# A change to a kernel

A Trainium2 kernel in raw Bass. Each change is traced through the code before it is run; then its result is given, and at the end why.

## The inputs

From the reference program:

~~~python
D_MODEL = 1024
BATCH = 1
SEQ = 512
DEPTH = 2
N_MIX_HEADS = 16
HEAD_DIM = D_MODEL // N_MIX_HEADS
N_HEADS_DIL = 6
DILATED_PAIRS = ((128, 1), (512, 4), (2048, 16))
N_HEADS_DIFF = 4
DIFF_QK_DIM = HEAD_DIM // 2
N_HEADS_SB = 6
D_MIX = (N_HEADS_DIL + N_HEADS_DIFF + N_HEADS_SB) * HEAD_DIM
IN_SIZES = (N_HEADS_DIL * HEAD_DIM,) * 3 + (N_HEADS_DIFF * 2 * DIFF_QK_DIM,) * 2 + (N_HEADS_DIFF * HEAD_DIM,) + (N_HEADS_SB * HEAD_DIM,) * 3
D_IN = sum(IN_SIZES)
D_FF = 2816
Q_BLOCK = 128
NORM_EPS = 1e-6
N_NORMS = 6
D_MIX_2 = D_MODEL
HG_WIDTH = D_MIX_2 // 2
HG_HEAD_DIM = 128
HG_HEADS = HG_WIDTH // HG_HEAD_DIM
HG_CHUNK = 64
NSA_WIDTH = D_MIX_2 - HG_WIDTH
NSA_HEAD_DIM = 64
NSA_HEADS = NSA_WIDTH // NSA_HEAD_DIM
NSA_KV_GROUPS = 2
NSA_HPG = NSA_HEADS // NSA_KV_GROUPS
CMP_BLOCK = 32
CMP_STRIDE = 16
CMP_HIDDEN = 128
SLC_BLOCK = 64
SLC_TOPK = 16
SLC_LOCAL = 2
WINDOW = 512
Q_BLOCK_2 = 64
N_BUCKETS = 32
MAX_DISTANCE = 128
ALPHA = (2.0 * DEPTH) ** 0.25
def setup_inputs(seed=0):
    out = dict(first_inputs(seed))
    for name, value in second_inputs(seed + 1).items():
        if name != "x":
            out[name + "_2"] = value
    return out
def setup_inputs(seed=0):
    import zlib
    import numpy as np
    out = dict(_drawn_inputs(seed))
    spreads = {}
    factors = {'diff_subln_gain': 3.321,
     'hg_lb_param_2': 4.544,
     'hg_norm_w_2': 8.0,
     'cmp_pos_k_2': 64.0,
     'cmp_pos_v_2': 47.011,
     'rel_bias_2': 8.0}
    for name, (base, spread) in spreads.items():
        noise = np.random.default_rng([zlib.crc32(name.encode()), seed]).standard_normal(out[name].shape)
        drawn = base * np.exp(spread * noise) if base else spread * noise
        out[name] = __import__('jax').numpy.asarray(drawn.astype(out[name].dtype))
    for name, factor in factors.items():
        out[name] = (out[name] * factor).astype(out[name].dtype)
    return out
~~~

## The kernel

This version passes the check below. Parts that the changes do not touch are left out, as marked.

~~~python
from contextlib import ExitStack
import math
import numpy as np
import concourse.bass as bass
from concourse import mybir
F32 = mybir.dt.float32
F32R = mybir.dt.float32r
BF16 = mybir.dt.bfloat16
ALU = mybir.AluOpType
ACT = mybir.ActivationFunctionType
AX_X = mybir.AxisListType.X
P = 128
S = 512
NT = S // P
D = 1024
KD = D // P
# ... lines 17 to 20 left out
WIDE = KD * P
# ... lines 22 to 29 left out
DH = 64
QA, KA, QB, KB, QC, KC = 0, 3, 6, 8, 10, 13
HG = 4
NSA = 8
LEVELS = 7
CMP_END = 31
NCMP = 31
VG = 280
# ... lines 38 to 40 left out
        self.tensor, self.width, self.at = tensor, width, 0
    def take(self, n):
        a = self.at
        self.at += n
        assert self.at <= self.width, (self.at, self.width)
        return self.tensor[:, a:self.at]
def triangle(a):
    return [0, 512, 896, 1152][a]
def build(nc, t):
    ctx = ExitStack()
    with ctx:
        bank = [ctx.enter_context(nc.psum_tensor(f"bank{i}", [P, 512], F32)) for i in range(8)]
        base = -(-nc.sbuf_base // 64) * 64
        def at(name, floats, shape, dt=F32):
# ... lines 55 to 59 left out
        hH = at("hH", 8192, [P, KD, S], F32R)
        hL = at("hL", 12288, [P, KD, S], F32R)
# ... lines 62 to 68 left out
        M = 27136
# ... lines 70 to 74 left out
        MW = ((nc.sbuf_usable_end - base) // 4 - M - S) // 16 * 16
# ... lines 76 to 79 left out
        mix = at("mix", M, [P, MW])
        projT = mix[:, 0:16 * S].rearrange("p (c s) -> p c s", c=16)
        nsem = {}
        def sem(name):
            nsem[name] = ctx.enter_context(nc.semaphore(name))
            return nsem[name]
# ... lines 86 to 96 left out
        o_hi = sem("o_hi")
# ... lines 98 to 116 left out
        s_ready = sem("s_ready")
        p_max = sem("p_max")
        p_exp = sem("p_exp")
        p_rec = sem("p_rec")
        p_norm = sem("p_norm")
        p_turn = sem("p_turn")
        p_back = sem("p_back")
        o_ready = sem("o_ready")
        o_taken = sem("o_taken")
# ... lines 126 to 136 left out
        d_rs = sem("d_rs")
        d_out = sem("d_out")
        y_done = sem("y_done")
        c_ready = sem("c_ready")
        w_in1 = sem("w_in1")
        win = sem("win")
        c_hid = sem("c_hid")
# ... lines 144 to 149 stand in the diff
        k_back = sem("k_back")
        suf_ready = sem("suf_ready")
        suf_exp = sem("suf_exp")
        kd_ready = sem("kd_ready")
        dec_ready = sem("dec_ready")
        dec_exp = sem("dec_exp")
        q_dec = sem("q_dec")
# ... lines 157 to 170 left out
        sc = Layout(work, 3072)
# ... lines 172 to 179 left out
        onesD, blk64, negL, ident, negones = (mats[:, i, :] for i in (MEAN, HEAD_MEAN, NEG_FROM, IDENT, NEG1))
        def slot_sem(eng, n, i=0, per=0):
            eng.wait_ge(slot_in[n % NSLOT], i * (16 * per // NSLOT) + 16 * (n // NSLOT + 1))
        def landed(eng, n, i=0, per=0):
# ... lines 184 to 189 left out
        def product(eng, out, n, c0, c1, hi, lo, first, last, per=0):
# ... lines 191 to 194 left out
        def load(eng, n, src, width, i=0, per=0):
# ... lines 196 to 214 left out
        def hi(eng, n, width=WIDE, i=0, per=0):
# ... lines 216 to 220 left out
            eng.activation(parts_of(n, per)[0][:, 0:width], ring[:, n % NSLOT, 0:width], ACT.Copy).then_inc(w_hi, 1)
        def lo(eng, n, width=WIDE, i=0, per=0):
# ... lines 223 to 226 left out
            eng.tensor_tensor(l[:, 0:width], ring[:, n % NSLOT, 0:width], h[:, 0:width],
                              ALU.subtract).then_inc(w_lo, 1)
# ... lines 229 to 235 left out
        def add_squares(eng, r, m, i=0, per=0):
# ... lines 237 to 245 left out
            eng.tensor_tensor(acc, acc, sq[:, m % 2, :], ALU.add).then_inc(sq_used, 1)
        def sum_x_squares(eng, p):
            eng.wait_ge(xsq_ready, 8 * p + 8)
            eng.tensor_reduce(acc, yT[:, :, :].rearrange("p c s -> p s c"), AX_X, ALU.add).then_inc(xsq_summed, 1)
        def pe_stat_out(eng, r):
# ... lines 251 to 253 left out
            eng.matmul(bank[6][:, :], onesD, sq[:, 1, :], start=False, stop=True,
                       skip_group_check=True).then_inc(stat_ready, 1)
        def pe_stat_in(eng, p, columns=False):
# ... lines 257 to 262 left out
        def act_root(eng, q, eps, on=6):
# ... lines 264 to 300 left out
        def dve_post(eng, q, n, g, h0=None, gains=None, b=None):
# ... lines 302 to 311 left out
        def pair_of(eng, n, h0, banks=(0, 2)):
            landed(eng, n + 1)
            for kc in range(KD):
                eng.wait_ge(h_ready, h0 + kc + 1)
                for u, out in enumerate(bank[b][:, :] for b in banks):
                    mm = product(eng, out, n + u, kc * P, (kc + 1) * P, hH[:, kc, :], hL[:, kc, :],
# ... lines 318 to 320 left out
        def pe_ffn(eng, c, n0, h0, free, stat=None):
            def slot(i, k, u, per=0):
                n = n0 + 2 * k + u
                landed(eng, n, i, 4)
                for kc in range(KD):
                    mm = product(eng, bank[k + 2 * u][:, :], n, kc * P, (kc + 1) * P,
# ... lines 327 to 342 left out
            def down(m, i=0, per=0, first=False):
                free(eng, m, i, per)
                kc = 0
                for s, tiles_ in enumerate(DOWN):
                    n = n1 + 3 * m + s
                    landed(eng, n, i, 3 * per)
                    for b in range(tiles_):
                        if first and kc in (0, KF - 2, KF - 1):
                            eng.wait_ge(g_free, KF * (c + 1) + 2 - (2, 1, 0)[(0, KF - 2, KF - 1).index(kc)])
                        mm = product(eng, bank[4 + m % 2][:, :], n, b * P, (b + 1) * P,
# ... lines 353 to 370 left out
        def act_y(eng, r, n1, per_tile, m, i=0, per=0):
# ... lines 372 to 374 left out
        def dve_y(eng, r, m, i=0, per=0):
# ... lines 376 to 384 left out
        def act_silu(eng, c, n0, stat=None):
# ... lines 386 to 467 left out
        def pe_proj_T(eng, n0, a, z, banks, h0=None, stat=None):
# ... lines 469 to 472 left out
            for j in range(j, z):
# ... lines 474 to 477 left out
                for kc in range(KD):
                    mm = product(eng, bank[banks[j % len(banks)]][:, :], n, kc * P, (kc + 1) * P,
# ... lines 480 to 501 left out
        def pe_proj_N(eng, n0, banks, w=512, per=(2, 2, 2, 2), taken=None):
# ... lines 503 to 518 left out
        def dve_proj_N(eng, n0, banks, dst, w=512, slots=4, scale=None):
# ... lines 520 to 527 left out
        sc = Layout(mix, MW)
        sc.take(16 * S)
        tab1 = sc.take(10 * S).rearrange("p (h s) -> p h s", h=10)
        PR = 8
# ... lines 532 to 537 left out
        diag = absz[:, 0:PR * P].rearrange("p (r n) -> p r n", r=PR)
# ... lines 539 to 568 left out
            def turn(u):
                h, i = units[u]
                ks = [k for k, (v, _) in enumerate(maps) if v == u]
                eng.wait_ge(p_norm, ks[-1] + 1)
                if u == 0:
                    eng.wait_ge(vp_free, 8)
                if u >= 2:
                    eng.wait_ge(p_back, u - 1)
                for j in range(i + 1):
                    for k in ks:
                        mm = eng.matmul(bank[3 + u % 2][:, j * P:(j + 1) * P], prob[k % PR][:, j * P:(j + 1) * P],
                                        diag[:, k % PR, :], start=(k == ks[0]), stop=(k == ks[-1]),
                                        skip_group_check=True)
                mm.then_inc(p_turn, 1)
            def pv(h):
                pair = h // 2
                eng.wait_ge(p_back, NT * (h + 1))
                if h % 2 == 0 and pair >= 2:
                    eng.wait_ge(o_taken, pair - 1)
                lo = (h % 2) * DH
                for j in range(NT):
                    mm = eng.matmul(bank[5 + 2 * (pair % 2)][lo:lo + DH, j * P:S],
                                    V1[:, j, h * DH:(h + 1) * DH], probT[:, h % 2, j, j * P:S],
                                    start=(j == 0), stop=(j == NT - 1), skip_group_check=True)
                mm.then_inc(o_ready, 1)
# ... lines 594 to 610 left out
            def post(u):
                h, i = units[u]
                for k, (v, which) in enumerate(maps):
                    if v != u:
                        continue
                    c = k % PR
                    eng.wait_ge(p_exp, k + 1)
                    eng.reciprocal(stat[:, 32 + c:33 + c], stat[:, 16 + c:17 + c]).then_inc(p_rec, 1)
                    eng.wait_ge(p_rec, k + 1)
                    eng.tensor_scalar(diag[:, c, :], ident, stat[:, 32 + c:33 + c], negcol if which else None,
                                      ALU.mult, *([ALU.mult] if which else [])).then_inc(p_norm, 1)
# ... lines 622 to 626 left out
            def take(pair):
                b = bank[5 + 2 * (pair % 2)][:, :]
                if pair < DIL // 2:
                    eng.wait_ge(o_hi, pair + 1)
                    eng.tensor_tensor(hL[:, pair, :], b, hH[:, pair, :], ALU.subtract).then_inc(o_taken, 1)
                else:
                    n = pair - DIL // 2
                    eng.wait_ge(d_rs, 2 * n + 2)
                    eng.scalar_tensor_tensor(dfull[:, n, :], b, subg, rs, ALU.mult, ALU.mult).then_inc(o_taken, 1)
# ... lines 636 to 659 left out
            def take(pair):
                eng.wait_ge(o_ready, 2 * pair + 2)
                b = bank[5 + 2 * (pair % 2)][:, :]
                if pair < DIL // 2:
                    eng.activation(hH[:, pair, :], b, ACT.Copy).then_inc(o_hi, 1)
                    return
                n = pair - DIL // 2
                eng.activation(dsq, b, ACT.Square).then_inc(d_sq, 1)
                eng.wait_ge(d_sum, n + 1)
                if n:
                    eng.wait_ge(o_taken, DIL // 2 + n)
                eng.activation(lnv, bank[6][:, :], ACT.Ln, bias=EPS_RMS).then_inc(d_rs, 1)
                eng.wait_ge(d_rs, 2 * n + 1)
                eng.activation(rs, lnv, ACT.Exp, scale=-0.5).then_inc(d_rs, 1)
# ... lines 674 to 723 left out
            def pv(h):
                eng.wait_ge(z_w, 4 * (h + 1))
                pair, lo = h // 2, (h % 2) * DH
                if h % 2 == 0 and pair >= 1:
                    eng.wait_ge(o_taken, 5 + pair)
                for a in range(NT):
                    mm = eng.matmul(bank[7][lo:lo + DH, a * P:S], V1[:, a, 640 + h * DH:640 + (h + 1) * DH],
                                    wts[:, h % 2, triangle(a):triangle(a) + (NT - a) * P],
                                    start=(a == 0), stop=(a == NT - 1), skip_group_check=True)
                mm.then_inc(z_pv, 1)
# ... lines 734 to 746 left out
            def take(pair):
                eng.wait_ge(o_hi, DIL // 2 + pair + 1)
                eng.tensor_tensor(hL[:, 5 + pair, :], bank[7][:, :], hH[:, 5 + pair, :],
                                  ALU.subtract).then_inc(o_taken, 1)
# ... lines 751 to 794 left out
            def take(pair):
                eng.wait_ge(z_pv, 2 * pair + 2)
                eng.activation(hH[:, 5 + pair, :], bank[7][:, :], ACT.Copy).then_inc(o_hi, 1)
# ... lines 798 to 805 left out
        def pe_out(eng, n0, free, made):
            def col(m):
                free(eng, m)
                landed(eng, n0 + m)
                for kc in range(KD):
                    if m == 0 and made[kc]:
                        eng.wait_ge(*made[kc])
                    mm = product(eng, bank[4 + m % 2][:, :], n0 + m, kc * P, (kc + 1) * P,
# ... lines 814 to 819 left out
        def start_layer(block):
# ... lines 821 to 828 left out
            def _(sp):
                clear(sp, 0)
            @block.scalar
            def _(act):
                clear(act, 1)
            @block.vector
            def _(dve):
                clear(dve, 2)
            @block.gpsimd
            def _(pool):
# ... lines 839 to 842 left out
        with nc.Block() as block:
            @block.sync
            def _(sp):
# ... lines 846 to 866 left out
            def _(pe):
# ... lines 868 to 877 left out
            def _(act):
# ... lines 879 to 884 left out
            def _(dve):
# ... lines 886 to 899 left out
            def _(pool):
# ... lines 901 to 913 left out
        with nc.Fori(0, DEPTH) as layer:
            with nc.Block() as block:
                @block.sync
                def _(sp):
# ... lines 918 to 932 left out
                def _(pe):
# ... lines 934 to 948 left out
                def _(act):
# ... lines 950 to 971 left out
                def _(dve):
# ... lines 973 to 1010 left out
                def _(pool):
# ... lines 1012 to 1022 left out
        HQ, HGT, NQ, KCM, VCM, KSL, KWI = 0, 4, 8, 12, 13, 14, 15
        yflat = yT[:, :, :].rearrange("p c s -> p (c s)")
        sc = Layout(mix, MW)
        sc.take(16 * S)
        forget_at = sc.at
        LF = sc.take(2048).rearrange("p (b n) -> p b n", b=NT)
        HV = sc.take(2048).rearrange("p (b n) -> p b n", b=NT)
        tab2 = mix[:, forget_at:forget_at + NSA * S].rearrange("p (h s) -> p h s", h=NSA)
# ... lines 1031 to 1033 left out
        posk, posv, w2k, w2v = par[:, 0:32], par[:, 32:64], par[:, 64:128], par[:, 128:192]
# ... lines 1035 to 1037 left out
        vg = sc.take(NT * VG).rearrange("p (b n) -> p b n", b=NT)
        gate = sc.take(NT * 24).rearrange("p (b n) -> p b n", b=NT)
        chid = sc.take(128).rearrange("p (k n) -> p k n", k=2)
        kcmp = sc.take(32)
        vcmp = sc.take(128)
# ... lines 1043 to 1048 left out
        sc.at = both_at
# ... lines 1050 to 1056 left out
        ST = sc.take(512).rearrange("p (r s) -> p r s", r=4)
# ... lines 1058 to 1062 left out
        QI = yflat[:, 3584:4096].rearrange("p (r s) -> p r s", r=4)
# ... lines 1064 to 1091 left out
        def act_forget(eng, n):
# ... lines 1093 to 1117 left out
            elif n == 9:
                step(eng.activation(T1, T1, ACT.Ln, bias=1.0), f_act)
        def dve_windows(eng):
            eng.wait_ge(tp_free, 2)
            for dst, j, pos_ in ((winK, KCM, posk), (winV, VCM, posv)):
                for g in range(2):
                    lo = g * DH
                    src = projT[lo:lo + DH, j, :].rearrange("p (n i) -> p i n", i=16)
                    for odd in range(2):
                        out = dst[odd * DH:(odd + 1) * DH, :, g * NCMP:(g + 1) * NCMP]
                        for half in range(2):
                            at_pos = pos_[lo:lo + DH, 16 * half + odd:16 * half + odd + 15:2]
                            eng.tensor_tensor(out[:, 8 * half:8 * half + 8, :],
                                              src[:, odd:odd + 15:2, half:half + NCMP],
                                              at_pos.unsqueeze(2).broadcast_to([DH, 8, NCMP]),
                                              ALU.add).then_inc(win, 1)
        def pe_compress(eng):
            eng.wait_ge(w_in1, 32)
            eng.wait_ge(win, 16)
            eng.wait_ge(tp_free, 4)
            for kind, (w1, src) in enumerate(((w1k, winK), (w1v, winV))):
                for i in range(16):
                    mm = eng.matmul(bank[0][:, kind * 64:kind * 64 + 2 * NCMP], w1[:, i, :], src[:, i, :],
                                    start=(i == 0), stop=(i == 15), skip_group_check=True)
            mm.then_inc(c_hid, 1)
            eng.wait_ge(c_act, 1)
# ... lines 1144 to 1151 stand in the diff
            eng.wait_ge(c_hid, 1)
            eng.activation(chid[:, :, 0:2 * NCMP],
                           bank[0][:, 0:128].rearrange("p (k n) -> p k n", k=2)[:, :, 0:2 * NCMP],
                           ACT.Gelu_apprx_tanh).then_inc(c_act, 1)
# ... lines 1156 to 1162 stand in the diff
                for b in range(NT):
                    mm = eng.transpose(bank[2 + h][:, b * P:(b + 1) * P], kN[:, b, h * P:(h + 1) * P], ident)
                mm.then_inc(k_turn, 1)
            eng.wait_ge(f_dve, 11)
            for b in range(3):
                eng.matmul(bank[[6, 7, 0][b]][:, :], mats[:, AFTER, :], LF[:, b, :],
                           start=True, stop=True).then_inc(suf_ready, 1)
        def act_hgrn_keys(eng):
            for h in range(HG):
# ... lines 1172 to 1174 left out
                eng.activation(kT[:, h, :], bank[2 + h][:, :], ACT.Copy).then_inc(k_back, 1)
            for b in range(3):
                eng.wait_ge(suf_ready, b + 1)
                eng.activation(KDE[:, b, :], bank[[6, 7, 0][b]][:, :], ACT.Exp).then_inc(suf_exp, 1)
        def dve_hgrn_keys(eng):
            for b in range(3):
                eng.wait_ge(suf_exp, b + 1)
                eng.tensor_tensor(KDE[:, b, :], KDE[:, b, :], kN[:, b, :], ALU.mult).then_inc(kd_ready, 1)
        HU = HG * NT
        def pe_hgrn(eng):
# ... lines 1185 to 1187 left out
            def decays(u):
# ... lines 1189 to 1191 left out
                for half in range(2):
                    mm = eng.matmul(bank[half][:, :], LF[:, b, h * P:(h + 1) * P],
                                    span[:, half * 512:half * 512 + 512], start=True, stop=True)
                mm.then_inc(dec_ready, 1)
            def scores(u):
# ... lines 1197 to 1204 left out
                eng.matmul(bank[3][:, 3 * P:4 * P], kT[:, h, b * P:(b + 1) * P],
                           projT[:, HQ + h, b * P:(b + 1) * P], start=True, stop=True,
                           skip_group_check=True).then_inc(a_ready, 1)
# ... lines 1208 to 1216 left out
            def output(u):
# ... lines 1218 to 1222 left out
                mm = eng.matmul(o, HV[:, b, h * P:(h + 1) * P], scs[:, u % 2, :], start=True,
                                stop=(b == 0), skip_group_check=True)
                if b:
                    n = 3 * h + b - 1
                    eng.wait_ge(st_ready, n + 1)
                    mm = eng.matmul(o, ST[:, n % 4, :], QI[:, u % 4, :], start=False, stop=True,
                                    skip_group_check=True)
                mm.then_inc(ho_ready, 1)
# ... lines 1231 to 1243 left out
        def act_hgrn(eng):
            for u in range(HU + 4):
                if u < HU:
# ... lines 1247 to 1251 left out
                    for half in range(2):
                        eng.activation(E[:, u % 2, half * 512:half * 512 + 512], bank[half][:, :],
                                       ACT.Exp).then_inc(dec_exp, 1)
# ... lines 1255 to 1258 left out
                if u >= 4 and (u - 4) % NT == NT - 1:
                    h = (u - 4) // NT
                    eng.wait_ge(hsum, h + 1)
                    eng.activation(lnv, bank[6][:, :], ACT.Ln, bias=EPS_RMS, scale=D / P).then_inc(hrs, 1)
# ... lines 1263 to 1265 left out
                    eng.activation(rs, lnv, ACT.Exp, scale=-0.5).then_inc(hrs, 1)
        def dve_hgrn(eng):
            eng.wait_ge(k_back, 4)
            def queries(u):
# ... lines 1270 to 1276 left out
                eng.tensor_tensor(QR[:, u % 2, :, :], E[:, u % 2, 0:LEVELS * P].rearrange("p (l s) -> p l s", l=LEVELS),
                                  q.unsqueeze(1).broadcast_to([P, LEVELS, P]), ALU.mult).then_inc(q_dec, 1)
                eng.tensor_tensor(QI[:, u % 4, :], E[:, u % 2, LEVELS * P:8 * P], q, ALU.mult).then_inc(q_dec, 1)
            queries(0)
            for u in range(HU + 3):
                if u < HU:
# ... lines 1283 to 1288 left out
                    for half in range(2):
                        eng.tensor_tensor(AM[:, half * 512:half * 512 + 512], bank[2 + half][:, :],
                                          lmask[:, half * 512:half * 512 + 512], ALU.mult).then_inc(a_mask, 1)
                    if b < NT - 1:
# ... lines 1293 to 1298 left out
                        else:
                            eng.wait_ge(st_ready, n)
                            eng.scalar_tensor_tensor(ST[:, n % 4, :], ST[:, (n - 1) % 4, :],
                                                     E[:, u % 2, 1023:1024], bank[7][:, 0:P],
                                                     ALU.mult, ALU.add).then_inc(st_ready, 1)
# ... lines 1304 to 1306 left out
                    eng.tensor_reduce(scs[:, u % 2, :], AM.rearrange("p (l s) -> p s l", l=8), AX_X,
                                      ALU.add).then_inc(a_sum, 1)
                if u >= 3 and (u - 3) % NT == NT - 1:
# ... lines 1310 to 1313 left out
                    eng.scalar_tensor_tensor(tmp[:, h % 2, :], bank[4 + h % 2][:, :], gwcol, rs,
                                             ALU.mult, ALU.mult).then_inc(hout, 1)
        def pool_hgrn(eng):
            def keys(u):
# ... lines 1318 to 1321 left out
                eng.tensor_tensor(KL[:, u % 2, :, :], E[:, u % 2, 0:LEVELS * P].rearrange("p (l s) -> p l s", l=LEVELS),
                                  kT[:, h, b * P:(b + 1) * P].unsqueeze(1).broadcast_to([P, LEVELS, P]),
                                  ALU.mult).then_inc(k_dec, 1)
            def gated(h, part):
                full = projT[:, HGT + h, :]
                if part == 0:
                    eng.wait_ge(hout, h + 1)
                    eng.wait_ge(silu_g, 4)
                    eng.tensor_tensor(full, tmp[:, h % 2, :], full, ALU.mult).then_inc(hmix, 1)
                elif part == 1:
                    eng.wait_ge(hmix, 3 * h + 1)
                    eng.tensor_copy(hH[:, h, :], full).then_inc(hmix, 1)
                else:
                    eng.wait_ge(hmix, 3 * h + 2)
                    eng.tensor_tensor(hL[:, h, :], full, hH[:, h, :], ALU.subtract).then_inc(hmix, 1)
            eng.wait_ge(k_back, 4)
            for u in range(HU):
                keys(u)
                if u >= 7 and (u - 7) % NT < 3:
                    gated((u - 7) // NT, (u - 7) % NT)
            for u in range(HU, HU + 7):
# ... lines 1343 to 1412 stand in the diff
            eng.tensor_scalar(g2d, g2d, 1.0, None, ALU.add).then_inc(p_rec, 1)
            eng.wait_ge(p_rec, 1)
            eng.reciprocal(g2d, g2d).then_inc(p_rec, 1)
            eng.wait_ge(p_rec, 2)
# ... lines 1417 to 1488 stand in the diff
                x, y = xT[:, m, :], yT[:, m, :]
            else:
                x, y = (v[:, bass.ds(i * per + m, 1), :].rearrange("p a s -> p (a s)") for v in (xT, yT))
            eng.scalar_tensor_tensor(y, x, ALPHA, bank[4 + m % 2][:, :], ALU.mult, ALU.add).then_inc(y_done, 1)
        def add_output(eng, q, m, i=0, per=0):
            eng.wait_ge(y_done, i * per + (8 * q + m + 3))
# ... lines 1495 to 1499 left out
            eng.tensor_tensor(acc, acc, y, ALU.add).then_inc(acc_steps, 1)
        def pe_layer_norm(eng, q):
            eng.wait_ge(acc_steps, 8 * q + 8)
            eng.matmul(bank[6][:, :], onesD, acc, start=True, stop=True).then_inc(stat_ready, 1)
            for m in range(KD):
                eng.wait_ge(sq_ready, 8 * q + m + 1)
                eng.matmul(bank[7][:, :], onesD, sq[:, m % 2, :], start=(m == 0), stop=(m == KD - 1),
                           skip_group_check=True).then_inc(sq_used, 1)
        def dve_ln(eng, q, g, b, h0):
            eng.wait_ge(stat_ready, q + 1)
            for m in range(KD):
                eng.tensor_tensor(yT[:, m, :], yT[:, m, :], bank[6][:, :], ALU.subtract).then_inc(c_ready, 1)
            dve_post(eng, q, 8 * q, g, h0, b=b)
        def pool_ln(eng, q, b):
            for m in range(1, KD):
                eng.wait_ge(t_ready, 8 * q + m + 1)
                eng.tensor_scalar(xT[:, m, :], tmp[:, m % 2, :], b[:, m:m + 1], None, ALU.add).then_inc(x_ready, 1)
# ... lines 1517 to 1530 left out
        with nc.Fori(0, DEPTH) as layer:
            with nc.Block() as block:
                @block.sync
                def _(sp):
# ... lines 1535 to 1538 left out
                    sp.dma_start(mix[:, forget_at + 4096:forget_at + 6144], t["table2"]).then_inc(par_in, 16)
# ... lines 1540 to 1544 left out
                    for k, c in enumerate(VG_ROWS):
# ... lines 1546 to 1549 left out
                    sp.dma_start(tab2, t["bias"]).then_inc(tab_in, 16)
# ... lines 1551 to 1553 left out
                    slot_sem(sp, n_next2 + 3)
                @block.tensor
                def _(pe):
                    pe_proj_T(pe, n_in2 + 2, 2, 4, T_BANKS)
                    pe_proj_N(pe, n_in2 + 4, (1, 3, 4, 5))
                    pe_compress(pe)
                    pe_proj_T(pe, n_in2 + 8, 4, 16, T_BANKS)
# ... lines 1561 to 1570 stand in the diff
                    pe_nsa(pe)
                    pe_out(pe, n_out2, ln_free(0), [(hmix, 12), None, None, None]
                           + [(o_taken, 1 + pair) for pair in range(4)])
                    pe_layer_norm(pe, 0)
                    pe_ffn(pe, 0, n_ffn2, 8, ln_free(1))
                    pe_layer_norm(pe, 1)
                    pair_of(pe, n_next2, 16)
                @block.scalar
                def _(act):
                    act.preload_act_table_set(EXP_LN)
                    def place(j):
                        return KCM + j if j < 4 else j - 4
                    def scale(p):
                        return -DH ** -0.5 if NQ <= p < NQ + 4 else 1.0
                    act_proj_T(act, n_in2, 0, 4, place, scale, False)
# ... lines 1586 to 1588 left out
                    act_proj_T(act, n_in2 + 8, 4, 16, place, scale, True)
                    for h in range(HG):
                        act.activation(projT[:, HGT + h, :], projT[:, HGT + h, :], ACT.Silu).then_inc(silu_g, 1)
# ... lines 1592 to 1594 left out
                    act.activation(gate, vg[:, :, 256:280], ACT.Exp, scale=-1.0).then_inc(gate_ready, 1)
# ... lines 1596 to 1608 left out
                def _(dve):
# ... lines 1610 to 1635 left out
                def _(pool):
# ... lines 1637 to 1645 left out
        with nc.Block() as block:
            @block.sync
            def _(sp):
# ... lines 1649 to 1652 left out
def constants():
# ... lines 1654 to 1657 left out
    mult = np.where((dist >= 0) & (count > 0), count, 1)
# ... lines 1659 to 1671 left out
def columns(w):
    k, n = w.shape
    return w.reshape(k // P, P, n // P, P).transpose(2, 1, 0, 3).reshape(n // P, P, k)
def rows(w, width, per):
    k, n = w.shape
    return w.reshape(k // P // per, per, P, width).transpose(0, 2, 1, 3).reshape(-1, P, per * width)
# ... lines 1678 to 1725 left out
def constants_2():
# ... lines 1727 to 1742 left out
    return onehot, np.concatenate([span.reshape(P, -1), mask.reshape(P, -1)], 1)
def laid_out_2(a, w_in_2, hg_lb_param_2, hg_norm_w_2, cmp_pos_k_2, cmp_w1_k_2, cmp_w2_k_2, cmp_pos_v_2,
               cmp_w1_v_2, cmp_w2_v_2, rel_bias_2, w_out_2, ln1_g_2, ln1_b_2, w_ffn_gate_2,
# ... lines 1746 to 1749 left out
    a["one8"] = np.ones((1, NSA), np.float32)
    a["valid"] = (np.arange(P) >= CMP_END).astype(np.float32)[:, None]
    w8, w11, vg, w1, par = [], [], [], {"k": [], "v": []}, []
    ln = []
    order = [h * DH + g * 4 * DH + d for h in range(4) for g in range(2) for d in range(DH)]
    for l in range(DEPTH):
        c = np.cumsum([0, 512, 512, 512, 512, 512] + [128] * 6 + [24])
# ... lines 1757 to 1763 stand in the diff
        for kind, w in (("k", cmp_w1_k_2), ("v", cmp_w1_v_2)):
            w1[kind].append(w[l].reshape(16, 2, DH, P).transpose(1, 2, 0, 3).reshape(P, -1))
        pos = [np.concatenate([p[l].T] * 2, 0) for p in (cmp_pos_k_2, cmp_pos_v_2)]
        par.append(np.concatenate(pos + [cmp_w2_k_2[l], cmp_w2_v_2[l], hg_norm_w_2[l][:, None]], 1))
        ln.append(np.concatenate([by_partition(v[l]) for v in (ln1_g_2, ln1_b_2, ln2_g_2, ln2_b_2)], 1))
    a["w8_2"] = np.concatenate(w8).reshape(DEPTH, -1, P, WIDE)
    a["down_2"] = np.concatenate(w11).reshape(DEPTH, -1, P, WIDE)
    a["vg_2"] = np.stack(vg)
    a["w1k"], a["w1v"] = np.stack(w1["k"]), np.stack(w1["v"])
    a["par2"], a["ln2"] = np.stack(par), np.stack(ln)
    a["flags"] = np.broadcast_to(np.array([[[0, 0, -BIG, 0]], [[1, -1, 0, 0]]], np.float32), (DEPTH, P, 4))
    a["lbp"] = np.broadcast_to(hg_lb_param_2.reshape(1, 1, DEPTH * 512), (DEPTH, P, DEPTH * 512))
def kernel(**inputs):
# ... lines 1777 to 1782 left out
    t["spread"] = nc.dram_tensor("spread", (NSA, 640), F32).ap()
    t["bias"] = nc.dram_tensor("bias", (P, NSA, S), F32).ap()
# ... lines 1785 to 1789 left out
~~~

## The check

Each version is built for the chip and then run in the instruction-level simulator with its race detector on. The run must end, and the outputs must be finite and agree with the reference within bounds. A version can fail by a data race, a semaphore race, a deadlock, NaN or inf, wrong values, a read of memory that it has not written, or a refusal by the build. The simulator fills memory that was never written with NaN and refuses most reads of bytes that still belong to an earlier tile. The race detector takes semaphore waits and drains, with what follows from them, as order. Queue order serves between TensorE's matmuls and transposes, except in the row-tile case below; on another engine it does not order a compute instruction's write after an earlier compute instruction's read, whatever the distance. It also counts as data races, when nothing orders them, two engines on one PSUM bank and 32-partition quadrant, reads included; two matmuls from different row tiles of one tiling mode into one bank and quadrant; and two Pool instructions in which different Q7 cores both read or both write the same 16 partitions, the cores being counted from each operand's start partition. A wait on an engine's compute instruction covers its earlier compute instructions. Most reads of SBUF or PSUM bytes last written under another tensor's name are refused, padding included.

## Change 1, to the kernel above

~~~diff
--- before.py
+++ after.py
@@ -144,6 +144,11 @@
         c_act = sem("c_act")
         c_out = sem("c_out")
         c_done = sem("c_done")
+        c_norm = sem("c_norm")
+        c_zero = sem("c_zero")
+        c_half = sem("c_half")
+        c_turn = sem("c_turn")
+        c_back = sem("c_back")
         f_act = sem("f_act")
         f_dve = sem("f_dve")
         k_turn = sem("k_turn")
@@ -1144,8 +1149,9 @@
             for g in range(2):
                 eng.matmul(bank[6][g * DH:(g + 1) * DH, 0:NCMP], w2k, chid[:, 0, g * NCMP:(g + 1) * NCMP],
                            start=True, stop=True, skip_group_check=True)
-            for g in range(2):
-                mm = eng.matmul(bank[7][0:NCMP, g * DH:(g + 1) * DH], chid[:, 1, g * NCMP:(g + 1) * NCMP], w2v,
+            for r in range(4):
+                g = r % 2
+                mm = eng.matmul(bank[7][32 * r:32 * r + NCMP, 0:DH], chid[:, 1, g * NCMP:(g + 1) * NCMP], w2v,
                                 start=True, stop=True, skip_group_check=True)
             mm.then_inc(c_out, 1)
         def act_compress(eng):
@@ -1156,7 +1162,9 @@
         def dve_compress(eng):
             eng.wait_ge(c_out, 1)
             eng.tensor_copy(kcmp[:, 0:NCMP], bank[6][:, 0:NCMP]).then_inc(c_done, 1)
-            eng.tensor_copy(vcmp[0:NCMP, :], bank[7][0:NCMP, 0:128]).then_inc(c_done, 1)
+            for r in range(4):
+                rows_g = slice(32 * r, 32 * r + NCMP)
+                eng.tensor_copy(vcmp[rows_g, 0:DH], bank[7][rows_g, 0:DH]).then_inc(c_done, 1)
         def pe_hgrn_keys(eng):
             eng.wait_ge(f_act, 8)
             for h in range(HG):
@@ -1343,70 +1351,95 @@
                 if (u - 7) % NT < 3:
                     gated((u - 7) // NT, (u - 7) % NT)
         sc.at = both_at
-        p3 = [sc.take(3 * S).rearrange("p (w s) -> p w s", w=3) for _ in range(2)]
-        p3.append(mix[:, 0:3 * S].rearrange("p (w s) -> p w s", w=3))
-        diag = mix[:, 3 * S:3 * S + 6 * P].rearrange("p (r w s) -> p r w s", r=2, w=3)
+        pslot = [sc.take(4 * S).rearrange("p (w g s) -> p w g s", w=2, g=2) for _ in range(2)]
+        pslot.append(mix[:, 0:4 * S].rearrange("p (w g s) -> p w g s", w=2, g=2))
         probS = sc.take(4096)
-        probC = sc.take(1024).rearrange("p (r s) -> p r s", r=2)
+        probC = projT[:, KCM:KCM + 2, :]
+        pslot_c = sc.take(4 * P).rearrange("p (r m n) -> p r m n", r=2, m=2)
         st3 = sc.take(64)
+        least, sums, recip = ([st3[:, 6 * (3 * k + r):6 * (3 * k + r) + 6] for r in range(3)] for k in range(3))
         pT = [probS.rearrange("p (w j s) -> p w j s", w=2, j=NT), yflat.rearrange("p (w j s) -> p w j s", w=2, j=NT)]
-        NU = NSA * NT
+        NU = 4 * NT
+        CMP, SLC, WIN = range(3)
+        MADE = ((CMP, 0), (SLC, 1), (CMP, 1), (SLC, 0), (WIN, 1), (WIN, 0))
+        READ = ((SLC, 1), (CMP, 0), (CMP, 1), (SLC, 0), (WIN, 1), (WIN, 0))
+        WRITTEN = (2, 3, 3, 4, 5, 6)
+        FREED = (3, 1, 3, 4, 5, 6)
         def cw(i):
             return 8 * i + 7
+        def cmp_slot(u, g):
+            hp, i = divmod(u, NT)
+            at = 64 * (i % 2) + 32 * g
+            return pslot_c[:, hp % 2, i // 2, at:at + cw(i)]
+        def score_bank(w, g, m):
+            if w == CMP:
+                return bank[4][:, 64 * g:64 * g + m]
+            return bank[2 * (w - 1) + g][:, 0:m]
         def pe_nsa(eng):
             eng.wait_ge(hout, 4)
-            eng.wait_ge(c_done, 2)
+            eng.wait_ge(c_done, 5)
             def scores(u):
-                h, i = divmod(u, NT)
-                g, hp = divmod(h, 4)
-                lo = g * DH
-                q = projT[lo:lo + DH, NQ + hp, i * P:(i + 1) * P]
-                for w, (keys, n) in enumerate(((kcmp[lo:lo + DH, 0:cw(i)], cw(i)),
-                                               (projT[lo:lo + DH, KSL, 0:(i + 1) * P], (i + 1) * P),
-                                               (projT[lo:lo + DH, KWI, 0:(i + 1) * P], (i + 1) * P))):
+                hp, i = divmod(u, NT)
+                n = (i + 1) * P
+                for o, (w, g) in enumerate(MADE):
+                    lo = g * DH
+                    keys = (kcmp[lo:lo + DH, 0:cw(i)], projT[lo:lo + DH, KSL, 0:n], projT[lo:lo + DH, KWI, 0:n])[w]
                     if u:
-                        eng.wait_ge(p_max, 3 * u + w - 2)
-                    eng.matmul(bank[w][:, 0:n], q, keys, start=True, stop=True).then_inc(s_ready, 1)
-            def turn(u):
-                h, i = divmod(u, NT)
-                for w in range(3):
-                    eng.wait_ge(p_norm, 3 * u + w + 1)
-                    if u:
-                        eng.wait_ge(p_back, 3 * u + w - 2)
-                    if w == 0:
-                        mm = eng.matmul(bank[6][0:cw(i), 0:P], p3[u % 3][:, 0, 0:cw(i)], diag[:, u % 2, 0, :],
-                                        start=True, stop=True)
-                    else:
-                        for j in range(i + 1):
-                            mm = eng.matmul(bank[2 + w][:, j * P:(j + 1) * P],
-                                            p3[u % 3][:, w, j * P:(j + 1) * P], diag[:, u % 2, w, :],
-                                            start=True, stop=True, skip_group_check=True)
+                        eng.wait_ge(p_max, 6 * (u - 1) + FREED[o])
+                    if w == CMP and g == 1:
+                        eng.wait_ge(s_ready, 6 * u + 1)
+                    eng.matmul(score_bank(w, g, cw(i) if w == CMP else n), projT[lo:lo + DH, NQ + hp, i * P:(i + 1) * P],
+                               keys, start=True, stop=True).then_inc(s_ready, 1)
+            def turn(u, w):
+                i = u % NT
+                for g in range(2):
+                    eng.wait_ge(p_norm, 4 * u + 2 * (w - 1) + g + 1)
+                    if u or w == WIN:
+                        eng.wait_ge(p_back, 4 * u + 2 * (w - 2) + g + 1)
+                    for j in range(i + 1):
+                        mm = eng.transpose(bank[5 + g][:, j * P:(j + 1) * P], pslot[u % 3][:, w - 1, g, j * P:(j + 1) * P],
+                                           ident)
                     mm.then_inc(p_turn, 1)
-            def pv(h):
-                g, pair, lo = h // 4, h // 2, (h % 2) * DH
-                eng.wait_ge(p_back, 12 * (h + 1))
-                if h % 2 == 0 and pair >= 2:
-                    eng.wait_ge(o_taken, pair - 1)
-                o = bank[5 + 2 * (pair % 2)]
+            def turn_cmp(hp):
+                eng.wait_ge(c_norm, 4 * hp + 4)
+                if hp:
+                    eng.wait_ge(o_taken, hp)
+                for m in range(2):
+                    mm = eng.transpose(bank[7][:, m * P:(m + 1) * P], pslot_c[:, hp % 2, m, :], ident)
+                mm.then_inc(c_turn, 1)
+            def pv(hp):
+                eng.wait_ge(p_back, 16 * (hp + 1))
+                eng.wait_ge(c_back, hp + 1)
+                o = bank[7]
                 for w in range(2):
                     for j in range(NT):
-                        eng.matmul(o[lo:lo + DH, j * P:S], vg[:, j, w * P + g * DH:w * P + (g + 1) * DH],
-                                   pT[h % 2][:, w, j, j * P:S], start=(w == 0 and j == 0), stop=False,
-                                   skip_group_check=True)
-                for i in range(NT):
-                    mm = eng.matmul(o[lo:lo + DH, i * P:(i + 1) * P], vcmp[0:cw(i), g * DH:(g + 1) * DH],
-                                    probC[0:cw(i), h % 2, i * P:(i + 1) * P], start=False, stop=(i == NT - 1),
-                                    skip_group_check=True)
+                        for g in range(2):
+                            lo = g * DH
+                            eng.matmul(o[lo:lo + DH, j * P:S], vg[:, j, w * P + lo:w * P + lo + DH],
+                                       pT[g][:, w, j, j * P:S], start=(w == 0 and j == 0), stop=False,
+                                       skip_group_check=True)
+                for i in (0, 2, 1, 3):
+                    if i == 1:
+                        mm.then_inc(c_half, 1)
+                        eng.wait_ge(c_half, hp + 1)
+                    for g in range(2):
+                        lo, row = g * DH, 64 * (i % 2) + 32 * g
+                        mm = eng.matmul(o[lo:lo + DH, i * P:(i + 1) * P], vcmp[row:row + cw(i), 0:DH],
+                                        probC[row:row + cw(i), hp % 2, i // 2 * P:(i // 2 + 1) * P], start=False,
+                                        stop=(i == NT - 1), skip_group_check=True)
                 mm.then_inc(o_ready, 1)
             scores(0)
             scores(1)
-            for u in range(NU + 1):
+            for u in range(NU):
                 if u + 2 < NU:
                     scores(u + 2)
-                if u < NU:
-                    turn(u)
-                if u >= 1 and (u - 1) % NT == NT - 1:
-                    pv((u - 1) // NT)
+                turn(u, SLC)
+                if u and u % NT == 0:
+                    pv(u // NT - 1)
+                turn(u, WIN)
+                if u % NT == NT - 1:
+                    turn_cmp(u // NT)
+            pv(NSA // 2 - 1)
         def dve_gates(eng):
             eng.wait_ge(gate_ready, 1)
             g2d = gate.rearrange("p b n -> p (b n)")
@@ -1417,72 +1450,89 @@
             eng.tensor_scalar(gate[:, 0, 0:8], gate[:, 0, 0:8], valid, None, ALU.mult).then_inc(p_rec, 1)
             eng.wait_ge(p_rec, 3)
         def dve_nsa(eng):
-            rec = [3]
             eng.wait_ge(tab_in, 16)
-            for u in range(NU + 3):
-                if u >= 3 and (u - 3) % (2 * NT) == 2 * NT - 1:
-                    pair = (u - 3) // (2 * NT)
-                    eng.wait_ge(o_hi, pair + 1)
-                    eng.tensor_tensor(hL[:, HG + pair, :], bank[5 + 2 * (pair % 2)][:, :], hH[:, HG + pair, :],
-                                      ALU.subtract).then_inc(o_taken, 1)
+            eng.memset(pslot_c[:, :, :, :], 0.0).then_inc(c_zero, 1)
+            eng.wait_ge(c_zero, 1)
+            def post(u):
+                hp, i = divmod(u, NT)
+                n, r = (i + 1) * P, u % 3
+                eng.wait_ge(p_exp, 6 * u + 6)
+                eng.reciprocal(recip[r], sums[r]).then_inc(p_rec, 1)
+                eng.wait_ge(p_rec, 2 * u + 4)
+                eng.tensor_tensor(recip[r].rearrange("p (g w) -> p g w", g=2), recip[r].rearrange("p (g w) -> p g w", g=2),
+                                  gate[:, i, :].rearrange("p (w g h) -> p g w h", w=3, g=2)[:, :, :, hp],
+                                  ALU.mult).then_inc(p_rec, 1)
+                eng.wait_ge(p_rec, 2 * u + 5)
+                at = 64 * (i % 2)
+                both = pslot_c[:, hp % 2, i // 2, at:at + 64].rearrange("p (g n) -> p g n", g=2)[:, :, 0:cw(i)]
+                eng.tensor_tensor(both, both, recip[r].rearrange("p (g w) -> p g w", g=2)[:, :, 0:1]
+                                  .broadcast_to([P, 2, cw(i)]), ALU.mult).then_inc(c_norm, 1)
+                for w in (SLC, WIN):
+                    for g in range(2):
+                        mine = pslot[r][:, w - 1, g, 0:n]
+                        eng.tensor_scalar(mine, mine, recip[r][:, 3 * g + w:3 * g + w + 1], None,
+                                          ALU.mult).then_inc(p_norm, 1)
+            def back_cmp(hp):
+                eng.wait_ge(c_turn, hp + 1)
+                if hp >= 2:
+                    eng.wait_ge(o_ready, hp - 1)
+                eng.tensor_copy(probC[:, hp % 2, 0:2 * P], bank[7][:, 0:2 * P]).then_inc(c_back, 1)
+            def take(hp):
+                eng.wait_ge(o_hi, hp + 1)
+                eng.tensor_tensor(hL[:, HG + hp, :], bank[7][:, :], hH[:, HG + hp, :], ALU.subtract).then_inc(o_taken, 1)
+            for u in range(NU + 2):
+                if u >= 6 and (u - 2) % NT == 0:
+                    take((u - 2) // NT - 1)
                 if u < NU:
-                    h, i = divmod(u, NT)
-                    n = (i + 1) * P
+                    hp, i = divmod(u, NT)
+                    n, r = (i + 1) * P, u % 3
                     c0 = S - P - i * P + CMP_END
-                    for w in range(3):
-                        m = cw(i) if w == 0 else n
-                        bias = tab2[:, h, c0:c0 + 16 * (m - 1) + 1:16] if w == 0 else tab2[:, h, S - n:S]
-                        eng.wait_ge(s_ready, 3 * u + w + 1)
-                        if u >= 3:
-                            eng.wait_ge(p_turn, 3 * (u - 3) + w + 1)
-                        a = (u % 3) * 3 + w
-                        eng.tensor_tensor_reduce(p3[u % 3][:, w, 0:m], bank[w][:, 0:m], bias, 1.0, 3.0e38,
-                                                 ALU.add, ALU.min, st3[:, a:a + 1]).then_inc(p_max, 1)
+                    for o, (w, g) in enumerate(READ):
+                        h = hp + 4 * g
+                        m = cw(i) if w == CMP else n
+                        bias = tab2[:, h, c0:c0 + 16 * (m - 1) + 1:16] if w == CMP else tab2[:, h, S - n:S]
+                        out = cmp_slot(u, g) if w == CMP else pslot[r][:, w - 1, g, 0:m]
+                        eng.wait_ge(s_ready, 6 * u + WRITTEN[o])
+                        if w == CMP:
+                            if hp >= 2:
+                                eng.wait_ge(c_turn, hp - 1)
+                        elif u >= 3:
+                            eng.wait_ge(p_turn, 4 * (u - 3) + 2 * (w - 1) + g + 1)
+                        eng.tensor_tensor_reduce(out, score_bank(w, g, m), bias, 1.0, 3.0e38,
+                                                 ALU.add, ALU.min, least[r][:, 3 * g + w:3 * g + w + 1]).then_inc(p_max, 1)
+                if u >= 5 and (u - 1) % NT == 0:
+                    back_cmp((u - 1) // NT - 1)
                 if 1 <= u <= NU:
-                    v = u - 1
-                    h, i = divmod(v, NT)
-                    a = (v % 3) * 3
-                    eng.wait_ge(p_exp, 3 * v + 3)
-                    eng.reciprocal(st3[:, 32 + a:35 + a], st3[:, 16 + a:19 + a]).then_inc(p_rec, 1)
-                    eng.wait_ge(p_rec, rec[0] + 1)
-                    eng.tensor_tensor(st3[:, 48 + a:51 + a], st3[:, 32 + a:35 + a],
-                                      gate[:, i, h:h + 17:8], ALU.mult).then_inc(p_rec, 1)
-                    eng.wait_ge(p_rec, rec[0] + 2)
-                    rec[0] += 2
-                    if v >= 2:
-                        eng.wait_ge(p_turn, 3 * (v - 1))
-                    for w in range(3):
-                        eng.tensor_scalar(diag[:, v % 2, w, :], ident, st3[:, 48 + a + w:49 + a + w], None,
-                                          ALU.mult).then_inc(p_norm, 1)
+                    post(u - 1)
+            take(NSA // 2 - 1)
         def act_nsa(eng):
             def back(u):
-                h, i = divmod(u, NT)
-                if i == 0 and h >= 2:
-                    eng.wait_ge(o_ready, h - 1)
-                for w in range(3):
-                    eng.wait_ge(p_turn, 3 * u + w + 1)
-                    if w == 0:
-                        eng.activation(probC[0:cw(i), h % 2, i * P:(i + 1) * P], bank[6][0:cw(i), 0:P],
+                hp, i = divmod(u, NT)
+                for w in range(2):
+                    for g in range(2):
+                        eng.wait_ge(p_turn, 4 * u + 2 * w + g + 1)
+                        if i == 0 and hp and w == 0 and g == 0:
+                            eng.wait_ge(o_ready, hp)
+                        eng.activation(pT[g][:, w, 0:i + 1, i * P:(i + 1) * P],
+                                       bank[5 + g][:, 0:(i + 1) * P].rearrange("p (j s) -> p j s", j=i + 1),
                                        ACT.Copy).then_inc(p_back, 1)
-                    else:
-                        eng.activation(pT[h % 2][:, w - 1, 0:i + 1, i * P:(i + 1) * P],
-                                       bank[2 + w][:, 0:(i + 1) * P].rearrange("p (j s) -> p j s", j=i + 1),
-                                       ACT.Copy).then_inc(p_back, 1)
+            def take(hp):
+                eng.wait_ge(o_ready, hp + 1)
+                eng.activation(hH[:, HG + hp, :], bank[7][:, :], ACT.Copy).then_inc(o_hi, 1)
             for u in range(NU + 2):
                 if u < NU:
-                    i = u % NT
-                    for w in range(3):
-                        m = cw(i) if w == 0 else (i + 1) * P
-                        a = (u % 3) * 3 + w
-                        eng.wait_ge(p_max, 3 * u + w + 1)
-                        eng.activation(p3[u % 3][:, w, 0:m], p3[u % 3][:, w, 0:m], ACT.Exp, scale=-1.0,
-                                       bias=st3[:, a:a + 1], accum_out=st3[:, 16 + a:17 + a]).then_inc(p_exp, 1)
+                    i, r = u % NT, u % 3
+                    for o, (w, g) in enumerate(READ):
+                        m = cw(i) if w == CMP else (i + 1) * P
+                        p = cmp_slot(u, g) if w == CMP else pslot[r][:, w - 1, g, 0:m]
+                        k = 3 * g + w
+                        eng.wait_ge(p_max, 6 * u + o + 1)
+                        eng.activation(p, p, ACT.Exp, scale=-1.0, bias=least[r][:, k:k + 1],
+                                       accum_out=sums[r][:, k:k + 1]).then_inc(p_exp, 1)
                 if 1 <= u <= NU:
                     back(u - 1)
-                if u >= 2 and (u - 2) % (2 * NT) == 2 * NT - 1:
-                    pair = (u - 2) // (2 * NT)
-                    eng.wait_ge(o_ready, 2 * pair + 2)
-                    eng.activation(hH[:, HG + pair, :], bank[5 + 2 * (pair % 2)][:, :], ACT.Copy).then_inc(o_hi, 1)
+                if u >= 5 and (u - 1) % NT == 0:
+                    take((u - 1) // NT - 1)
         def dve_sum(eng, q, n1, per_tile, m, i=0, per=0):
             eng.wait_ge(slots_done, i * (per * per_tile) + (n1 + per_tile * (m + 1)))
             if per == 0:
@@ -1561,10 +1611,10 @@
                     pe.wait_ge(vp_free, 4)
                     pe_proj_N(pe, n_in2 + 20, (1, 3, 4, 5))
                     pe.wait_ge(tp_free, 16)
-                    pe.wait_ge(c_done, 2)
+                    pe.wait_ge(c_done, 5)
                     pe_proj_N(pe, n_vg, (6, 7, 0, 2), VG, VG_ROWS)
                     pe.wait_ge(vp_free, 12)
-                    pe.wait_ge(c_done, 2)
+                    pe.wait_ge(c_done, 5)
                     pe.wait_ge(par_in, 96)
                     pe_hgrn_keys(pe)
                     pe_hgrn(pe)
@@ -1757,7 +1807,7 @@
         hq, hf, hi, hg, nq, kc, vc, ks, vs, kw, vw, gt = (w_in_2[l][:, c[i]:c[i + 1]] for i in range(12))
         turned = np.concatenate([hq, hg, nq[:, order]], 1)
         w8 += [columns(np.concatenate([kc, vc, ks, kw], 1)), rows(hf, 512, 2), columns(turned),
-               rows(hi, 512, 2), columns(w_out_2[l]),
+               rows(hi, 512, 2), columns(np.concatenate([w_out_2[l][:512], w_out_2[l][512:][order]])),
                gate_up(w_ffn_gate_2[l], w_ffn_up_2[l])]
         vg.append(parts(np.concatenate([vs, vw, gt], 1).reshape(KD, P, VG), VG_ROWS, VG))
         w11.append(down(w_ffn_down_2[l]))
~~~

### Trace

1. The hunks, in order.
- Semaphores: adds c_norm, c_zero, c_half, c_turn, c_back.
- pe_compress: four 31x64 products into bank 7 at partitions 0/32/64/96, columns 0:64.
- dve_compress: four copies into vcmp, so c_done ends at 5.
- NSA buffers: pslot, probC in projT chunks 12 and 13, pslot_c, a repacked st3.
- pe_nsa: units are (hp, i) with both groups. Scores use banks 0-4, turns banks 5 and 6, compressed turn and output bank 7.
- dve_nsa and act_nsa: rewritten to match.
- Tensor block: c_done waits become 5.
- Host: rows 512: of w_out_2 are permuted by `order`.

2. Compress. r=0..3 gives g=0,1,0,1, lhsT 128x31, output partitions 32r..32r+30. The K=128 products use column tiles 32r, which are legal positions. c_out is on the last, so all four have ended. DVE writes vcmp rows 32r..32r+30, and 1+4=5 matches every printed c_done wait. pv reads `vcmp[row:row+cw(i), 0:DH]` with row 64*(i%2)+32g and cw 7, 15, 23, 31: all written, and row/32 mod 2 equals g.

3. Space. Old: 3072+4096+1024+64=8256 floats. New: 4096+4096+512+64=8768, 512 more. both_at is on left-out lines, so the total cannot be formed. The hgrn tensors sharing this region are large (kN alone is 2048), so growth here is small.

4. Is the memset of pslot_c ordered after the hgrn users of those bytes? Before it, DVE ran the last hout, which needs rs from ACT, which waited on hsum from PE after the last output product. That PE position covers E, KL, QR and AM consumers through a_sum, k_dec and dec_exp. `c_zero` is then waited before the first TTR writes the slot. Padding columns 7..31 etc. stay zero, since each i owns its 32-column field. Closed.

5. Reused regions. pslot[2] is mix 0:2048, the HQ chunks, first written at u=2 after s_ready 14; PE issued that after hout 4, beyond its HQ reads. Pool's `gated` touches chunks 4-7 only. probC takes chunks 12 and 13, whose readers were the windows. pT[1], yflat, is now written from u=0 by ACT; QI there was read by PE before hout, and ACT waits p_turn 1. All are ordered.

6. Bank 4 holds both compressed scores, from row tiles 0 and 64. Can they meet? MADE puts (CMP,0) first, and (CMP,1) is preceded by `eng.wait_ge(s_ready, 6 * u + 1)`. Reader side: READ positions are S1=1, C0=2, C1=3, S0=4, W1=5, W0=6. WRITTEN 2,3,3,4,5,6 makes the C0 read wait for both bank 4 writes. FREED 3,1,3,4,5,6 for C0,S1,C1,S0,W1,W0 makes the next C0 wait for both reads. No collision in banks 0-4.

7. Turns. For unit u, p_norm runs S0,S1,W0,W1, values 4u+1..4u+4; waits 4u+2(w-1)+g+1 agree. The bank 5+g reuse wait for SLC is 4u+g-1, back of W,g in u-1 (4(u-1)+2+g+1). For WIN it is 4u+g+1, the SLC back of this unit. DVE reuse of pslot at u=3 waits p_turn 1..4 individually, in READ order 2,1,4,3. Correct.

8. Small columns. least[r] is rewritten at u after post(u-3) waited p_exp. sums[r] is rewritten by ACT after p_max 6u+1, behind DVE's reciprocal. recip[r] at u=15 overwrites u=12's: DVE iteration 15 waited p_turn 52, which followed p_norm 52. p_rec: dve_gates leaves 3, the reciprocal makes 2u+4, the product 2u+5. The gate view has columns 8w+4g+hp, matching head hp+4g.

9. pv in bank 7. The w=0, j=0 products start both halves over all 512 columns, each half its own quadrants, so the bits survive. Compressed products have K at most 31: do different row tiles reach one quadrant? i=0 and 2 use rows 0 (g0, partitions 0-63) and 32 (g1, 64-127); i=1 and 3 use 64 and 96. Between the sets, c_half is incremented on i=2, g=1 and waited at hp+1. Stop falls on i=3, the last. Within a set, the two row tiles hit different quadrants. Closed.

10. Transposed compressed layout: pslot_c[:, hp%2, m, :] has columns (i%2, g, key); the transpose gives rows 64(i%2)+32g+key and block columns m*P, exactly what pv reads. Bank 7 chain: c_turn, back_cmp copy, c_back, pv, o_ready, ACT take, o_hi, DVE take, o_taken, next turn_cmp. Every hand-over is waited. probC slot reuse at hp=2 waits o_ready 1, and slot writes at hp=2 wait c_turn 1.

11. Deadlock, middle trip hp=1. PE iteration 3 issues scores(5), the turns of 3, and turn_cmp(0), needing c_norm 4 from post(3) in DVE iteration 4. DVE iteration 5 reads unit 5, does back_cmp(0), post(4). PE iteration 4 does scores(6) on p_max of unit 5, turn(4,SLC), pv(0) on p_back 16 (ACT iteration 4) and c_back 1. ACT iteration 5 waits o_ready 1 in back(4), then PE's WIN turn proceeds, then take(0). DVE iteration 6 starts with take(0) on o_hi 1, before unit 6 is read; scores(7) in PE iteration 5 needs unit 6, and nothing in iteration 4 does. It moves.

12. Last trip. turn_cmp(3) needs c_norm 16 (DVE iteration 16) and o_taken 3 (take(2), iteration 14). back_cmp(3) comes in iteration 17, pv(3) on p_back 64 and c_back 4, ACT take(3) in its iteration 17, then DVE's closing take. o_taken reaches 4, as pe_out's waits need.

13. Host order. Bank 7 partition g*64+d of pair hp is head hp+4g. `order` lists h*64+g*256+d in that sequence, as `nq[:, order]` does, so w_out_2 rows agree with hH chunk HG+hp.

14. Weighed. No step reached a fault. The riskiest new access is the set of row-tiled products sharing bank 7, closed by `eng.wait_ge(c_half, hp + 1)`; its twin in bank 4 is closed by the s_ready wait. What remains open is the unseen both_at and how left-out lines clear semaphores. The forecast is a pass.

Verdict before the run: it passes the check (chance of passing: 85 in 100).

### Result

The version passed the check. It also gave the right result on a Trainium2 chip.

## Why change 1 passed

A near version failed with a data race:

~~~text
PsumBankConflict: PSUM bank conflict (core 0): DVE READ(bank4) and the earlier PE WRITE(bank4) both use PSUM bank 4, partitions 0-31, and nothing orders them: the earlier instruction is PE instruction #9703 and engine DVE is only synchronized with PE instructions through #9700.
Prior Instruction I-6942 :  PE Matmult wait:S[s_ready]>=1 out=[dt.float32@bank4_set+64:[[512, 128], [1, 7]]] in=[dt.float32@mix_69_set+1651205:[[25552, 64], [1, 7]], dt.float32@mix_69_set+1639424:[[25552, 64], [1, 128]]] start_tensor_calc=True stop_tensor_calc=True tile_size=(64, 128) tile_position=(64, 0)  update:S[s_ready]++1
[cut]
~~~

From that version to this one (the hunks that bear on the fault; 13 others are left out):

~~~diff
--- before.py
+++ after.py
@@ -1359,7 +1362,14 @@
         NU = 4 * NT
         CMP, SLC, WIN = range(3)
-        ORDER = ((CMP, 0), (SLC, 1), (SLC, 0), (CMP, 1), (WIN, 0), (WIN, 1))
+        MADE = ((CMP, 0), (SLC, 1), (CMP, 1), (SLC, 0), (WIN, 1), (WIN, 0))
+        READ = ((SLC, 1), (CMP, 0), (CMP, 1), (SLC, 0), (WIN, 1), (WIN, 0))
+        WRITTEN = (2, 3, 3, 4, 5, 6)
+        FREED = (3, 1, 3, 4, 5, 6)
         def cw(i):
             return 8 * i + 7
+        def cmp_slot(u, g):
+            hp, i = divmod(u, NT)
+            at = 64 * (i % 2) + 32 * g
+            return pslot_c[:, hp % 2, i // 2, at:at + cw(i)]
         def score_bank(w, g, m):
             if w == CMP:
@@ -1368,13 +1378,13 @@
         def pe_nsa(eng):
             eng.wait_ge(hout, 4)
-            eng.wait_ge(c_done, 3)
+            eng.wait_ge(c_done, 5)
             def scores(u):
                 hp, i = divmod(u, NT)
                 n = (i + 1) * P
-                for o, (w, g) in enumerate(ORDER):
+                for o, (w, g) in enumerate(MADE):
                     lo = g * DH
                     keys = (kcmp[lo:lo + DH, 0:cw(i)], projT[lo:lo + DH, KSL, 0:n], projT[lo:lo + DH, KWI, 0:n])[w]
                     if u:
-                        eng.wait_ge(p_max, 6 * u + o - 5)
+                        eng.wait_ge(p_max, 6 * (u - 1) + FREED[o])
                     if w == CMP and g == 1:
                         eng.wait_ge(s_ready, 6 * u + 1)
@@ -1475,21 +1488,21 @@
                     n, r = (i + 1) * P, u % 3
                     c0 = S - P - i * P + CMP_END
-                    for o, (w, g) in enumerate(ORDER):
+                    for o, (w, g) in enumerate(READ):
                         h = hp + 4 * g
                         m = cw(i) if w == CMP else n
                         bias = tab2[:, h, c0:c0 + 16 * (m - 1) + 1:16] if w == CMP else tab2[:, h, S - n:S]
-                        out = pslot_c[:, r, 32 * g:32 * g + m] if w == CMP else pslot[r][:, w - 1, g, 0:m]
-                        eng.wait_ge(s_ready, 6 * u + o + 1)
-                        if u >= 3:
-                            if w == CMP:
-                                eng.wait_ge(c_turn, u - 2)
-                            else:
-                                eng.wait_ge(p_turn, 4 * (u - 3) + 2 * (w - 1) + g + 1)
+                        out = cmp_slot(u, g) if w == CMP else pslot[r][:, w - 1, g, 0:m]
+                        eng.wait_ge(s_ready, 6 * u + WRITTEN[o])
+                        if w == CMP:
+                            if hp >= 2:
+                                eng.wait_ge(c_turn, hp - 1)
+                        elif u >= 3:
+                            eng.wait_ge(p_turn, 4 * (u - 3) + 2 * (w - 1) + g + 1)
                         eng.tensor_tensor_reduce(out, score_bank(w, g, m), bias, 1.0, 3.0e38,
                                                  ALU.add, ALU.min, least[r][:, 3 * g + w:3 * g + w + 1]).then_inc(p_max, 1)
+                if u >= 5 and (u - 1) % NT == 0:
+                    back_cmp((u - 1) // NT - 1)
                 if 1 <= u <= NU:
                     post(u - 1)
-                if 2 <= u:
-                    c_out_of(u - 2)
             take(NSA // 2 - 1)
         def act_nsa(eng):
~~~

The likeliest break is bank 4, where both groups' compressed scores lie side by side: `bank[4][:, 64 * g:64 * g + m]`. The check's rule counts a TensorE write and a DVE read of one bank and quadrant as a race even at different columns. The PSUM page of the Trainium skill says the same of the chip.

In the near version `ORDER` made (CMP, 0) first and (CMP, 1) fourth, and DVE read (CMP, 0) after `eng.wait_ge(s_ready, 6 * u + o + 1)`, so after one product. The message names that write: bank 4 at +64, 7 columns, tile_position (64, 0), wait s_ready>=1. That is group 1 of unit 0. It is PE #9703 while DVE had reached only #9700, which fits a fourth and a first product; that #9700 is (CMP, 0) and that the read is group 0's are likely.

This version makes (CMP, 1) third in `MADE`. DVE reads (CMP, 0) after `eng.wait_ge(s_ready, 6 * u + WRITTEN[o])` with WRITTEN 3, so both writes have ended. In the other direction, FREED 3 makes the next unit's (CMP, 0) write wait for both reads. The near version's `6 * u + o - 5` let it wait for one read only (not run). In this version the compressed transposes write bank 7, so they do not touch bank 4.

The trace in hindsight. The forecast was right. Step 6 decided it: it paired WRITTEN with MADE and FREED with READ, and recounting gives the same 3 for both bank 4 reads and 3 for both bank 4 writes. Steps 9 and 10 closed the bank 7 risks, the row tiles through `c_half` and the hand-overs through `c_turn`, `c_back`, `o_ready`, `o_hi` and `o_taken`. Step 3 could not form the space total, because both_at is left out; the build settles that. Step 4's order of DVE work before the memset rests on left-out lines, and the clearing of semaphores between layers was left open. The passing check settles both for the simulator, and the stated chip result shows a right output there.

To carry over. When two score products of different groups share a PSUM bank at disjoint columns, check that the first read waits for the last write into that bank, and the next unit's first write for the last read, counting each semaphore in its own producer's order.
